# A change to a kernel

A Trainium2 kernel in raw Bass. Each change is traced through the code before it is run; then its result is given, and at the end why.

## The inputs

From the reference program:

~~~python
D_MODEL = 1024
BATCH = 1
SEQ = 512
DEPTH = 1
DEC_BATCH = 1
DEC_SEQ = 2048
PAST_LEN = 128
N_MEM = 256
BRANCH_W = 512
N_BRANCH = 3
EPS = 1e-6
GLA_HEADS = 4
GLA_DK = 64
GLA_DV = 128
GLA_RANK = 16
GLA_TAU = 16.0
GLA_CHUNK = 64
GLA_Q = GLA_HEADS * GLA_DK
GLA_V = GLA_HEADS * GLA_DV
DIFF_HEADS = 4
DIFF_HD = 64
DIFF_DV = 2 * DIFF_HD
DIFF_QK = DIFF_HEADS * 2 * DIFF_HD
DIFF_V = DIFF_HEADS * DIFF_DV
Q_BLOCK = 128
CROSS_HEADS = 4
CROSS_HD = 128
CROSS_Q = CROSS_HEADS * CROSS_HD
SPLITS = (GLA_Q, GLA_Q, GLA_V, 2 * GLA_RANK, BRANCH_W,
          DIFF_QK, DIFF_QK, DIFF_V, BRANCH_W,
          CROSS_Q, BRANCH_W, N_BRANCH * D_MODEL)
IN_COLS = GLA_Q * 2 + GLA_V + 2 * GLA_RANK + BRANCH_W + DIFF_QK * 2 + DIFF_V + BRANCH_W + CROSS_Q + BRANCH_W + N_BRANCH * D_MODEL
kernel_name = "hybrid_gla_diffattn_memxattn_encoder"
_drawn_inputs = setup_inputs
def setup_inputs(seed: int = 0) -> dict:
    key = jax.random.key(seed)
    ks = jax.random.split(key, 17)
    f32 = jnp.float32
    nrm = lambda k, s: jax.random.normal(k, s, f32)
    return {
        "x_prompt": nrm(ks[0], (BATCH, SEQ, D_MODEL)),
        "x_sample": nrm(ks[1], (DEC_BATCH, DEC_SEQ, D_MODEL)),
        "mem_prompt": nrm(ks[2], (BATCH, N_MEM, D_MODEL)),
        "mem_sample": nrm(ks[3], (DEC_BATCH, N_MEM, D_MODEL)),
        "norm_g": 1.0 + 0.02 * nrm(ks[4], (DEPTH, D_MODEL)),
        "w_in": nrm(ks[5], (DEPTH, D_MODEL, IN_COLS)) * D_MODEL ** -0.5,
        "gla_gate_w2": nrm(ks[6], (DEPTH, 2, GLA_RANK, GLA_Q)) * GLA_RANK ** -0.5,
        "gla_gate_b": 0.1 * nrm(ks[7], (DEPTH, 2, GLA_Q)),
        "gla_norm_g": 1.0 + 0.02 * nrm(ks[8], (DEPTH, GLA_DV)),
        "diff_lambda": 0.1 * nrm(ks[9], (DEPTH, 4, DIFF_HD)),
        "diff_norm_g": 1.0 + 0.02 * nrm(ks[10], (DEPTH, DIFF_DV)),
        "mem_norm_g": 1.0 + 0.02 * nrm(ks[11], (DEPTH, D_MODEL)),
        "w_mem_kv": nrm(ks[12], (DEPTH, D_MODEL, 2 * CROSS_Q)) * D_MODEL ** -0.5,
        "w_branch": nrm(ks[13], (DEPTH, N_BRANCH, BRANCH_W, D_MODEL)) * BRANCH_W ** -0.5,
        "w_out": nrm(ks[14], (DEPTH, D_MODEL, D_MODEL)) * D_MODEL ** -0.5,
        "final_norm_g": 1.0 + 0.02 * nrm(ks[15], (D_MODEL,)),
    }
def setup_inputs(seed=0):
    import zlib
    import numpy as np
    out = dict(_drawn_inputs(seed))
    spreads = {}
    factors = {'norm_g': 3.57,
     'gla_gate_b': 4.502,
     'gla_norm_g': 8.0,
     'diff_lambda': 8.0,
     'diff_norm_g': 8.0,
     'mem_norm_g': 8.0,
     'final_norm_g': 2.859}
    for name, (base, spread) in spreads.items():
        noise = np.random.default_rng([zlib.crc32(name.encode()), seed]).standard_normal(out[name].shape)
        drawn = base * np.exp(spread * noise) if base else spread * noise
        out[name] = __import__('jax').numpy.asarray(drawn.astype(out[name].dtype))
    for name, factor in factors.items():
        out[name] = (out[name] * factor).astype(out[name].dtype)
    return out
~~~

## The kernel

This version passes the check below. Parts that the changes do not touch are left out, as marked.

~~~python
import concourse.bass as bass
from concourse import mybir
from contextlib import ExitStack
import numpy as np
FP32 = mybir.dt.float32
FP32R = mybir.dt.float32r
I32 = mybir.dt.int32
ALU = mybir.AluOpType
ACT = mybir.ActivationFunctionType
AXX = mybir.AxisListType.X
P = 128
D = 1024
KT = D // P
SEQS = (512, 2048)
TOK = sum(SEQS)
N_MEM = 256
MEM = 2 * N_MEM
ROWS = TOK + MEM
CH = 512
# ... lines 20 to 23 left out
GV = 128
RANK = 16
TAU = 16.0
W = 512
N_FEAT = 16
GQ_BLOCK, GK_BLOCK, DQ_BLOCK, DK_BLOCK, CQ_BLOCK = 0, 2, 4, 8, 12
# ... lines 30 to 42 left out
class Mem:
# ... lines 44 to 46 left out
    def sb(self, name, shape, dtype=FP32, side="left"):
        return self.ctx.enter_context(self.nc.sbuf_tensor(f"{self.phase}_{name}", shape, dtype, side=side))
    def ps(self, name, shape):
        return self.ctx.enter_context(self.nc.psum_tensor(f"{self.phase}_{name}", shape, FP32))
    def sem(self, name):
        s = self.nc.alloc_semaphore(f"{self.phase}_{name}")
        self.allocated.append(s)
        return s
    def block(self, used, last=False):
        def clear():
            used.extend(self.allocated)
            if last:
                self.nc.clear_and_free_semaphores(used)
                used.clear()
                self.nc.all_engine_barrier()
        self.ctx.callback(clear)
        return self.ctx.enter_context(self.nc.Block())
    def sems(self, name, n):
        return [self.sem(f"{name}{i}") for i in range(n)]
def rows(ap, start, n):
    return ap[bass.ds(start, n), :]
def block3(ap, i):
    return ap[bass.ds(i, 1)].rearrange("o p k c -> p (o k) c")
class Early:
    RAW = 4
    def __init__(self, nc, ctx):
        m = Mem(nc, ctx, "early")
        self.raw = m.sb("raw", [P, self.RAW, KT, P])
        self.glr = m.sb("glr", [4 * RANK + 1, 2, P])
        self.decay_w = m.sb("decay_w", [4 * RANK + 1, 2 * H * GK])
        self.w_in = [m.sems(f"w_in_{which}", self.RAW) for which in ("forward", "backward")]
        self.glr_in = m.sems("glr_in", 2)
        self.decay_in = m.sem("decay_in")
        self.ones_ready = m.sem("ones_ready")
    def load_w(self, sp, which, w_zg, units):
        for u, (_, n) in enumerate(units[:self.RAW]):
            sp.dma_start(self.raw[:, u], w_zg[n]).then_inc(self.w_in[which][u], 16)
    def load_gates(self, sp, narrowT, w2):
        sp.dma_start(self.decay_w[:, :], w2).then_inc(self.decay_in, 16)
        for j in range(2):
            sp.dma_start(self.glr[0:4 * RANK, j], narrowT[0:4 * RANK, j * P:(j + 1) * P]).then_inc(self.glr_in[j], 16)
class Ahead:
    HD, KC, TMAX = 64, 512, max(SEQS)
    KS = TMAX // KC
    def __init__(self, nc, ctx, featT, featT_lo, alibi_dram):
        m = Mem(nc, ctx, "ahead")
        self.table = m.sb("table", [P, 2 * self.TMAX - P], side="right")
        self.k = m.sb("k", [P, self.KS, 2, self.KC], FP32R, side="right")
        self.q_high = m.sb("q_high", [P, 2, 2, CH], FP32R, side="right")
        self.q_low = m.sb("q_low", [P, 2, 2, CH], FP32R, side="right")
        self.k_in, self.q_in = m.sems("k_in", self.KS), m.sems("q_in", 2)
        self.table_in = m.sem("table_in")
        self.semaphores = m.allocated
        self.featT, self.featT_lo, self.alibi = featT, featT_lo, alibi_dram[:, ALIBI_MID - (self.TMAX - P):ALIBI_MID + self.TMAX]
        self.near = slice(self.TMAX - SEQS[0], self.TMAX - P + SEQS[0])
    def load_k(self, sp, s, h, cols, c):
        HD = self.HD
        for i in range(2):
            for half, dram, first_block in ((c % 2, self.featT, DK_BLOCK), (1 - c % 2, self.featT_lo, DK_BLOCK - DQ_BLOCK)):
                sp.dma_start(self.k[HD * half:HD * (half + 1), s, i].bitcast(FP32), dram[first_block + h, HD * i:HD * (i + 1), cols]).then_inc(self.k_in[s], 16)
    def load_q(self, sp, b, h, tok):
        HD = self.HD
        for i in range(2):
            rows_of = slice(HD * i, HD * (i + 1))
            for half in range(2):
                on = slice(HD * half, HD * (half + 1))
                sp.dma_start(self.q_high[on, b, i].bitcast(FP32), self.featT[DQ_BLOCK + h, rows_of, tok]).then_inc(self.q_in[b], 16)
                sp.dma_start(self.q_low[on, b, i].bitcast(FP32), self.featT_lo[h, rows_of, tok]).then_inc(self.q_in[b], 16)
    def load_near(self, sp):
        sp.dma_start(self.table[:, self.near], self.alibi[:, self.near]).then_inc(self.table_in, 16)
    def load_far(self, sp):
        sp.dma_start(self.table[:, :self.near.start], self.alibi[:, :self.near.start]).then_inc(self.table_in, 16)
        sp.dma_start(self.table[:, self.near.stop:], self.alibi[:, self.near.stop:]).then_inc(self.table_in, 16)
class Chain:
    def __init__(self, engine, semaphore, base=0):
        self.engine, self.semaphore, self.base, self.n = engine, semaphore, base, 0
    def __call__(self, instruction):
        self.n += 1
        instruction.then_inc(self.semaphore, 1)
        self.engine.wait_ge(self.semaphore, self.base + self.n)
RSQRT_STEPS = 11
def rsqrt(step, dve, out, v, tmp):
    step(dve.tensor_scalar(tmp.bitcast(I32), v.bitcast(I32), 1, None, ALU.logical_shift_right))
    step(dve.tensor_scalar(out.bitcast(I32), tmp.bitcast(I32), -1.0, float(0x5F3759DF), ALU.mult, ALU.add))
    for _ in range(3):
        step(dve.tensor_tensor(tmp, out, out, ALU.mult))
        step(dve.scalar_tensor_tensor(tmp, tmp, -0.5, v, ALU.mult, ALU.mult))
        step(dve.scalar_tensor_tensor(out, tmp, 1.5, out, ALU.add, ALU.mult))
def rsqrt_by_psum(step, dve, out, v, tmp):
    step(dve.tensor_scalar(tmp.bitcast(I32), v.bitcast(I32), 1, None, ALU.logical_shift_right))
    step(dve.tensor_scalar(out.bitcast(I32), tmp.bitcast(I32), -1.0, float(0x5F3759DF), ALU.mult, ALU.add))
    for _ in range(3):
        step(dve.scalar_tensor_tensor(tmp, v, -0.5, out, ALU.mult, ALU.mult))
        step(dve.tensor_tensor(tmp, tmp, out, ALU.mult))
        step(dve.scalar_tensor_tensor(out, tmp, 1.5, out, ALU.add, ALU.mult))
def product3(pe, out, a_hi, a_lo, b_hi, b_lo, first, last):
    pe.matmul(out, a_hi, b_hi, start=first, stop=False)
    pe.matmul(out, a_hi, b_lo, start=False, stop=False)
    return pe.matmul(out, a_lo, b_hi, start=False, stop=last)
def phase_project(nc, used, h, early, w_zg, w2, ident, x_all, gains, ident_dram, w_stream, w_narrow, w_values, w_mem, w_mem_values, hT_hi, hT_lo, featT, featT_lo, narrowT, values,
                  memkT, mem_v):
    with ExitStack() as ctx:
        m = Mem(nc, ctx, "proj")
        HD = 64
        BANKS, TT, COLS, SLOTS, OUTS, NC = 4, CH // P, W // P, 2, 3, TOK // CH
# ... lines 152 to 159 left out
        first_unit = [min(u for u, x in enumerate(units) if x[1] == c) for c in range(NC + 1)] + [len(units)]
# ... lines 161 to 165 left out
        stream_units = [u for u, x in enumerate(units) if x[0] == "stream"]
        stream_pieces = [n for n, x in enumerate(pieces) if x[0] == "stream"]
        piece_of = {u: n for u, n in zip(stream_units, stream_pieces)}
        order_of = {n: i for i, n in enumerate(stream_pieces)}
        split_at = {}
        for n, x in enumerate(pieces):
# ... lines 172 to 208 left out
        def in_parts(u):
            kind, c, i, _ = units[u]
            return kind == "stream" and c < MEMC and DQ_BLOCK <= i < CQ_BLOCK
        part_units = [u for u in range(len(units)) if in_parts(u)]
        narrow_units = [u for u, x in enumerate(units) if x[0] == "narrow"]
# ... lines 214 to 223 left out
        def split_into(n):
# ... lines 225 to 227 left out
            if kind == "values":
                cols = slice(col * P, (col + 1) * P)
                return wv_hi[:, i, :, cols], wv_lo[:, i, :, cols]
# ... lines 231 to 235 left out
        def _(sp):
# ... lines 237 to 259 left out
            for c in range(NC):
                for s in range(STREAM):
                    load_piece(RESIDENT + c * STREAM + s)
                    if s in (0, 1, 7, 8):
                        load_x((c + 1) * TT + (0, 1, 7, 8).index(s))
# ... lines 265 to 271 left out
        def _(act):
# ... lines 273 to 289 left out
            def store_h(c):
                cols = slice(c * CH, (c + 1) * CH)
                act.wait_ge(hi_ready, TT * (c + 1))
                act.dma_start(hT_hi[:, :, cols].rearrange("k p t -> p k t"), h_hi[:, c % 2].bitcast(FP32)).then_inc(h_stored[c % 2], 16)
                act.wait_ge(lo_ready, TT * (c + 1))
                act.dma_start(hT_lo[:, :, cols].rearrange("k p t -> p k t"), h_lo[:, c % 2].bitcast(FP32)).then_inc(h_stored[c % 2], 16)
            def store_low(u):
                _, c, i, _ = units[u]
                n = part_units.index(u)
                act.wait_ge(low_out, n + 1)
                act.dma_start(featT_lo[i - DQ_BLOCK, :, c * CH:(c + 1) * CH], out_lo[:, n % 2].bitcast(FP32)).then_inc(low_stored[n % 2], 16)
            def evacuate(u):
                kind, c, i, t = units[u]
                act.wait_ge(unit_done, u + 1)
                if u >= OUTS:
                    act.wait_ge(stored[u % OUTS], 16 * (u // OUTS))
                    if in_parts(u - OUTS):
                        act.wait_ge(low_out, part_units.index(u - OUTS) + 1)
                if in_parts(u):
                    scale = HD ** -0.5 / SLOPES[i - DQ_BLOCK] if i < DK_BLOCK else 1.0
                    act.activation(out[:, u % OUTS].bitcast(FP32R), acc[:, u % BANKS], ACT.Copy, scale=scale).then_inc(evacuated, 1)
                else:
                    filled = slice(0, 2 * NR if kind == "narrow" else P)
# ... lines 313 to 316 left out
                tok = slice(c * CH + t * P, c * CH + (t + 1) * P)
                cols = slice(c * CH, (c + 1) * CH)
                if kind == "narrow":
                    dst = narrowT[:, cols]
                elif kind == "values":
                    dst = mem_v[t * P:(t + 1) * P, :] if c == MEMC else values[i][tok, :]
                else:
                    dst = memkT[i] if c == MEMC else featT[i, :, cols]
# ... lines 325 to 338 left out
            for u, (kind, c, i, t) in enumerate(units):
# ... lines 340 to 360 left out
        def _(dve):
# ... lines 362 to 375 left out
            def low(n):
                c, t = divmod(n, TT)
                dve.wait_ge(hi_ready, n + 1)
                for j in range(2):
                    half = slice(4 * j, 4 * j + 4)
# ... lines 381 to 391 left out
            def low_part(u):
                i, n = units[u][2], part_units.index(u)
                scale = HD ** -0.5 / SLOPES[i - DQ_BLOCK] if i < DK_BLOCK else 1.0
# ... lines 395 to 400 left out
            low(0)
            norm(1)
            for n in range(1, TT):
                if n + 1 < TT:
                    norm(n + 1)
                low(n)
            for u, (kind, c, i, t) in enumerate(units):
# ... lines 408 to 415 left out
                if c < NC and 0 <= j < TT and r == 3:
                    low((c + 1) * TT + j)
# ... lines 418 to 427 left out
        def _(pe):
# ... lines 429 to 435 left out
            def first_product():
                tok = slice(0, P)
                pe.wait_ge(hi_ready, 1)
                for half in range(2):
                    cols = slice(half * CH // 2, (half + 1) * CH // 2)
                    pe.wait_ge(hi_resident, (half + 1) * COLS // 2)
                    for k in range(KT):
                        pe.matmul(acc[:, 0, cols], h_hi[:, 0, k, tok], wv_hi[:, 0, k, cols], start=half == 0 and k == 0, stop=False)
# ... lines 444 to 450 left out
            def product(u):
                kind, c, i, t = units[u]
                b = c % 2
                if u >= BANKS:
                    pe.wait_ge(evacuated, u - BANKS + 1)
                    if in_parts(u - BANKS):
                        pe.wait_ge(low_out, part_units.index(u - BANKS) + 1)
# ... lines 458 to 476 left out
                for k in range(KT):
                    if kind == "values":
                        tok = slice(t * P, (t + 1) * P)
# ... lines 480 to 487 left out
            for u, (kind, c, i, t) in enumerate(units):
# ... lines 489 to 500 left out
def gla_matrices():
    sums = np.zeros((2, P, 2, P), np.float32)
# ... lines 503 to 505 left out
    for n, half in enumerate(LEVELS):
        block, odd = x // half, (x // half) % 2 == 1
        pairs[0, n] = odd & (s // half == block - 1)
    sums[1] = sums[0, ::-1, :, ::-1]
    pairs[1] = pairs[0, :, ::-1, ::-1]
    picked = np.zeros((P, 2, len(LEVELS), P // 2), np.int32)
    for d in range(2):
        for n, half in enumerate(LEVELS):
# ... lines 514 to 516 left out
    half = LEVELS[n]
# ... lines 518 to 520 left out
class Dense:
    RAW, WEIGHTS, OUTS, PER = Early.RAW, 3, 2, 3 * KT
    def __init__(self, m, h, early, which, held, hT_hi, hT_lo, w_zg, zg, units, targets, silu, banks):
        self.dram = hT_hi, hT_lo, w_zg, zg
# ... lines 525 to 528 left out
        self.first_of = [min(u for u, (c, _) in enumerate(units) if c == chunk) for chunk in self.chunks] + [len(units)]
# ... lines 530 to 545 left out
    def place(self, u):
        c, n = self.units[u]
        return c, n, self.chunks.index(c)
    def load_h(self, sp, index):
        hT_hi, hT_lo, _, _ = self.dram
        c, b = self.chunks[index], index % self.buffers
        cols = slice(c * CH, (c + 1) * CH)
        if index >= self.buffers:
            sp.wait_ge(self.unit_done, self.first_of[index - self.buffers + 1])
        for k in range(KT):
            sp.dma_start(self.h_hi[:, b, k].bitcast(FP32), hT_hi[k][:, cols]).then_inc(self.h_in[b], 16)
            sp.dma_start(self.h_lo[:, b, k].bitcast(FP32), hT_lo[k][:, cols]).then_inc(self.h_in[b], 16)
    def load_w(self, sp, u):
# ... lines 559 to 561 left out
        sp.dma_start(self.raw[:, u % self.RAW], self.dram[2][self.place(u)[1]]).then_inc(self.w_in[u % self.RAW], 16)
    def store(self, sp, u):
        c, n, _ = self.place(u)
        sp.wait_ge(self.evacuated, u + 1)
        sp.dma_start(self.dram[3][n, :, c * CH:(c + 1) * CH], self.out[:, u % self.OUTS]).then_inc(self.out_stored[u % self.OUTS], 16)
    def begin_transfers(self, sp):
        for index in range(self.held, self.buffers):
            self.load_h(sp, index)
    def transfers(self, sp, slot):
        for u in self.ended[slot]:
            self.load_w(sp, u + self.RAW)
            self.store(sp, u)
            if u + 1 in self.first_of:
                index = self.first_of.index(u + 1) - 1 + self.buffers
                if index < len(self.chunks):
                    self.load_h(sp, index)
# ... lines 578 to 606 left out
    def low(self, pool, u):
# ... lines 608 to 612 left out
    def products_until(self, pe, count):
        high = 2 * KT
        while self.emitted < count:
            u, i = divmod(self.emitted, self.PER)
            if u:
                k, part = divmod(i, 3)
            else:
                k, part = divmod(i, 2) if i < high else (i - high, 2)
            c, n, index = self.place(u)
            s, b = u % self.WEIGHTS, index % self.buffers
            if i == 0:
# ... lines 624 to 629 left out
                if u in self.first_of and index >= self.held:
                    loads = sum(i % self.buffers == b for i in range(self.held, index + 1))
# ... lines 632 to 634 left out
            a = (self.w_hi, self.w_hi, self.w_lo)[part][:, s, k]
            x = (self.h_hi, self.h_lo, self.h_hi)[part][:, b, k]
# ... lines 637 to 640 left out
def spread_over(total, shares, repeats):
    shares = shares * repeats
    return [total * sum(shares[:i + 1]) // sum(shares) for i in range(len(shares))]
def phase_gla_forward(nc, used, h, early, ident, featT, narrowT, w2, v_dram, sums_dram, picked_dram, diag_dram,
                      o_dram, qb_dram, kb_dram, decb_dram, hT_hi, hT_lo, w_zg, zg):
    with ExitStack() as ctx:
        m = Mem(nc, ctx, "glaf")
        S, PAIRS, NL = 2, H // 2, len(LEVELS)
# ... lines 649 to 665 left out
        sums = m.sb("sums", [P, 2, 2 * P], FP32R)
# ... lines 667 to 708 left out
        def group_of(j):
            return sum(j >= first for first in FIRSTS) - 1
        def head_rows(h):
            return slice(GK * (h % 2), GK * (h % 2 + 1))
# ... lines 713 to 717 left out
        def _(sp):
            def load_tile(j):
                b, tok = j % S, slice(j * P, (j + 1) * P)
                if j >= S:
                    sp.wait_ge(delta_done, j - S + 1)
                sp.dma_start(qk[:, b], featT[0:4, :, tok].rearrange("n p t -> p n t")).then_inc(qk_in[b], 16)
# ... lines 724 to 743 left out
        def _(pool):
            for u in range(dense.count):
                dense.low(pool, u)
        @block.tensor
        def _(pe):
            def levels(j, d, first, last):
                pe.wait_ge(picked_done, j * PK + 1 + d * NL + first)
                for n in range(first, last):
# ... lines 752 to 775 left out
            for j in range(N):
# ... lines 777 to 781 left out
                for d in range(2):
                    for a in range(PAIRS):
                        for n, half in enumerate((L_hi, L_lo)):
# ... lines 785 to 812 left out
                for a in range(PAIRS):
                    cols = slice(a * GV, (a + 1) * GV)
                    for h in (2 * a, 2 * a + 1):
                        pe.matmul(o_ps[:, h % 2, cols], att[:, h % 2, a], v[:, b, h], start=True, stop=False)
                    for h in (2 * a, 2 * a + 1):
                        r = head_rows(h)
                        done = pe.matmul(o_ps[:, h % 2, cols], Q[r, 0, a, INTER - 1], state[r, a], start=False, stop=True)
# ... lines 820 to 826 left out
        def _(act):
# ... lines 828 to 837 left out
            def ends(j, d):
# ... lines 839 to 846 left out
                for y, kind in enumerate((LAST, INTER)):
# ... lines 848 to 864 left out
            for j in range(N):
                b, slot, tok = j % S, j * PER, slice(j * P, (j + 1) * P)
# ... lines 867 to 905 left out
        def _(dve):
# ... lines 907 to 918 left out
            def spans(j, d):
# ... lines 920 to 922 left out
                for n, half in enumerate(LEVELS):
# ... lines 924 to 981 left out
def phase_gla_backward(nc, used, h, early, ahead, ident, v_dram, o_dram, qb_dram, kb_dram, decb_dram, gain_dram, item_hi, item_lo, hT_hi, hT_lo, w_zg, zg):
    with ExitStack() as ctx:
        m = Mem(nc, ctx, "glab")
        S, L, PAIRS = 2, 3, H // 2
# ... lines 986 to 1025 left out
        def group_of(n):
            return sum(n >= first for first in FIRSTS) - 1
        def head_rows(h):
            return slice(GK * (h % 2), GK * (h % 2 + 1))
        @block.sync
        def _(sp):
            def load_tile(n):
                b, tok = n % L, slice(order[n] * P, (order[n] + 1) * P)
# ... lines 1034 to 1042 left out
            def load_z(n):
                if n >= S:
                    sp.wait_ge(gated, n - S + 1)
                tok = slice(order[n] * P, (order[n] + 1) * P)
                sp.dma_start(z[:, n % S], zg[0:H, :, tok].rearrange("h p t -> p h t")).then_inc(z_in[n % S], 16)
            def store(n):
                b, tok = n % S, slice(order[n] * P, (order[n] + 1) * P)
                sp.wait_ge(out_ready, n + 1)
                for half, dram in ((out_hi, item_hi), (out_lo, item_lo)):
                    sp.dma_start(dram[0:H, :, tok].rearrange("h p t -> p h t"), half[:, b].bitcast(FP32)).then_inc(stored[b], 16)
# ... lines 1053 to 1056 left out
            for n in range(N):
# ... lines 1058 to 1065 left out
                if n == N // 2:
                    ahead.load_q(sp, 0, 0, slice(0, CH))
                if n == N // 2 + 2:
                    ahead.load_k(sp, 0, 0, slice(0, CH), 0)
                if n == N // 2 + 4:
                    ahead.load_near(sp)
# ... lines 1072 to 1077 left out
        def _(pool):
            for u in range(dense.count):
                dense.low(pool, u)
# ... lines 1081 to 1166 left out
        def _(act):
            dense.high(act, 0)
            act.preload_act_table(ACT.Sigmoid)
            def sigmoid(n):
                b = n % S
                act.wait_ge(z_in[b], 16 * (n // S + 1))
                if n >= S:
                    act.wait_ge(z_silu, n - S + 1)
                act.activation(sig[:, b].rearrange("p h t -> p (h t)"), z[:, b].rearrange("p h t -> p (h t)"), ACT.Sigmoid).then_inc(z_sig, 1)
            def take(n):
                b = n % S
                act.wait_ge(gated, n + 1)
                if n >= S:
                    act.wait_ge(stored[b], 32 * (n // S))
                act.activation(out_hi[:, b].rearrange("p h t -> p (h t)"), prod[:, b].rearrange("p h t -> p (h t)"), ACT.Copy).then_inc(out_high, 1)
            for u in range(1, dense.WEIGHTS):
                dense.high(act, u)
            for n in range(N):
                dense.copies(act, 2 * n - 1)
                dense.copies(act, 2 * n)
                sigmoid(n)
                if n:
                    take(n - 1)
            dense.copies(act, 2 * N - 1)
            take(N - 1)
def phase_diff(nc, used, ahead, front, ident, v_dram, lambda_dram, gain_dram, zg, item_hi, item_lo):
    with ExitStack() as ctx:
        m = Mem(nc, ctx, "diff")
        HD, G, LAG, TMAX, KC, SLOTS = 64, 4, 5, max(SEQS), 512, 3
        WIDE, PARTS = 2 * KC, 2
        heads = [(sum(SEQS[:g]), T, h) for g, T in enumerate(SEQS) for h in range(H)]
        groups = [(n, first + c * CH) for n, (first, T, h) in enumerate(heads) for c in range(T // CH)]
        first_group = [min(i for i, (n, _) in enumerate(groups) if n == head) for head in range(len(heads))] + [len(groups)]
        NG = len(groups)
        TURNS = NG * G
        units = [heads[n][1] // KC for n, _ in groups]
        chunks_before = [G * sum(units[:i]) for i in range(NG + 1)]
        def score_units(T):
            return 2 * -(-T // WIDE)
        scores_before = [G * sum(score_units(heads[n][1]) for n, _ in groups[:i]) for i in range(NG + 1)]
        KS = TMAX // KC
        keys = [(n, c) for n, (_, T, _) in enumerate(heads) for c in range(T // KC)]
        k, q_high, q_low, table = ahead.k, ahead.q_high, ahead.q_low, ahead.table
        p = front.p
        v = m.sb("v", [P, 2, TMAX // P, P])
        a = m.sb("a", [P, 2, G, TMAX])
        aT = m.sb("aT", [P, 2, G * P])
        outT = m.sb("outT", [P, G * P])
        sq = m.sb("sq", [P, G * P])
        diag = m.sb("diag", [P, G, P])
        y = m.sb("y", [P, G * P])
        z = m.sb("z", [P, 2, G * P])
        out_hi, out_lo = (m.sb(f"out_{s}", [P, 2, G * P], FP32R) for s in ("hi", "lo"))
        ones = m.sb("ones", [P, P])
        gain = m.sb("gain", [P, 1])
        lam_in = m.sb("lam_in", [P, 2, 2, HD])
        lam_products = m.sb("lam_products", [P, 2, HD])
        lam = m.sb("lam", [P, 6])
        mx = m.sb("mx", [P, SLOTS, 2, TMAX // WIDE])
        neg_max = m.sb("neg_max", [P, SLOTS, 2])
        sums = m.sb("sums", [P, 4, G, 2])
        inverse = m.sb("inverse", [P, SLOTS])
        ratio = m.sb("ratio", [P, SLOTS])
        stat = m.sb("stat", [P, 4, G])
        s_ps = m.ps("s_ps", [P, 2, PARTS, KC])
        t_ps = m.ps("t_ps", [P, 2, G * P])
        oT_ps = m.ps("oT_ps", [P, G * P])
        n_ps = m.ps("n_ps", [P, G * P])
        lam_sem, gain_in = (m.sem(n) for n in ("lam_sem", "gain_in"))
        k_in, q_in, table_in = ahead.k_in, ahead.q_in, ahead.table_in
        m.allocated += ahead.semaphores
        v_in = m.sems("v_in", 2)
        ones_ready = m.sem("ones_ready")
        lam_steps = m.sem("lam_steps")
        lam_exp = m.sem("lam_exp")
        scores_done = m.sem("scores_done")
        biased = m.sem("biased")
        max_steps = m.sem("max_steps")
        p_ready = m.sem("p_ready")
        ratio_steps = m.sem("ratio_steps")
        near_done = m.sem("near_done")
        far_scaled = m.sem("far_scaled")
# ... lines 1249 to 1259 left out
        y_ready = m.sem("y_ready")
        gated = m.sem("gated")
        gain_ready = m.sem("gain_ready")
        out_high = m.sem("out_high")
        out_ready = m.sem("out_ready")
        stored = m.sems("stored", 2)
        block = m.block(used, last=True)
        NORM_STEPS = 2 + RSQRT_STEPS
        class Turn:
            def __init__(self, t):
                self.n, self.live = t, t < TURNS
                self.g = t // G
                self.slot, self.j = t % SLOTS, t % G
                if self.live:
                    self.head, self.t0 = groups[self.g]
                    self.first, self.T, self.h = heads[self.head]
                    self.tile = (self.t0 - self.first) // P + self.j
                    self.units = score_units(self.T)
                    self.c0 = scores_before[self.g] + self.j * self.units
                    self.width = min(self.T, WIDE)
                    self.opens_group = self.j == 0
                    self.opens_head = self.opens_group and self.g == first_group[self.head]
        class Old:
            def __init__(self, t):
                self.g, self.quarter = (t - LAG) // G, (t - LAG) % G
                self.head = groups[self.g][0]
                self.nk = heads[self.head][1] // P
                self.units = units[self.g]
                self.k0 = chunks_before[self.g] + self.quarter * self.units
        def old_of(t):
            return Old(t) if LAG <= t < TURNS + LAG else None
        def closing(t):
            g = (t - LAG) // G - 1
            return g if (t - LAG) % G == 0 and 0 <= g < NG else None
        LAST = TURNS + LAG + 1
        @block.sync
        def _(sp):
            def load_k(n):
                head, c = keys[n]
                first, T, h = heads[head]
                s, cols = n % KS, slice(first + c * KC, first + (c + 1) * KC)
                if n >= KS:
                    old, oc = keys[n - KS]
                    sp.wait_ge(scores_done, scores_before[first_group[old + 1]] - score_units(heads[old][1]) + 2 * (oc // PARTS) + 2)
                ahead.load_k(sp, s, h, cols, c)
            def load_q(g):
                head, t0 = groups[g]
                b, h = g % 2, heads[head][2]
                if g >= 2:
                    sp.wait_ge(scores_done, scores_before[g - 1])
                ahead.load_q(sp, b, h, slice(t0, t0 + CH))
            def load_v(head):
                first, T, h = heads[head]
                b = head % 2
                if head >= 2:
                    sp.wait_ge(values_done, chunks_before[first_group[head - 1]])
                sp.dma_start(v[:, b, 0:T // P], v_dram[first:first + T, h * P:(h + 1) * P].rearrange("(n p) v -> p n v", p=P)).then_inc(v_in[b], 16)
            def load_z(g):
                head, t0 = groups[g]
                if g >= 2:
                    sp.wait_ge(gated, g - 1)
                sp.dma_start(z[:, g % 2], zg[H + heads[head][2], :, t0:t0 + CH]).then_inc(z_in[g % 2], 16)
            def store(g):
                head, t0 = groups[g]
                sp.wait_ge(out_ready, g + 1)
                for half, dram in ((out_hi, item_hi), (out_lo, item_lo)):
                    sp.dma_start(dram[H + heads[head][2], :, t0:t0 + CH], half[:, g % 2].bitcast(FP32)).then_inc(stored[g % 2], 16)
            sp.dma_start(lam_in[:, :, :, :], lambda_dram).then_inc(lam_sem, 16)
            load_k(1)
            load_q(1)
            load_v(0)
            sp.dma_start(gain[:, :], gain_dram).then_inc(gain_in, 16)
            load_k(2)
            load_k(3)
            ahead.load_far(sp)
            load_z(0)
            load_z(1)
            for g in range(NG):
                head = groups[g][0]
                if g >= 1 and g + 1 < NG:
                    load_q(g + 1)
                if g >= 3:
                    store(g - 3)
                    load_z(g - 1)
                for n in range(1, len(heads)):
                    if g == first_group[n - 1] + (n > 1):
                        load_v(n)
                if g + 1 == first_group[head + 1]:
                    for n in range(KS, len(keys)):
                        if keys[n][0] == head + 1:
                            load_k(n)
            load_z(NG - 1)
            sp.wait_ge(near_done, TURNS)
            sp.wait_ge(far_done, TURNS)
            front.load(sp)
            for g in range(NG - 3, NG):
                store(g)
            for b in range(2):
                sp.wait_ge(stored[b], NG // 2 * 32)
        @block.gpsimd
        def _(pool):
            pool.memset(ones[:, :], 1.0).then_inc(ones_ready, 1)
            def far(o):
                half = slice(o.T // 2, o.T)
                pool.wait_ge(ratio_steps, 2 * o.n + 2)
                pool.tensor_scalar(p[:, o.slot, 1, half], p[:, o.slot, 1, half], ratio[:, o.slot:o.slot + 1], None, ALU.mult).then_inc(far_scaled, 1)
                if o.g >= 2:
                    pool.wait_ge(turned, chunks_before[o.g - 1])
                pool.wait_ge(far_scaled, o.n + 1)
                pool.tensor_tensor(a[:, o.g % 2, o.j, half], p[:, o.slot, 1, half], p[:, o.slot, 0, half], ALU.add).then_inc(far_done, 1)
            def low_output(g):
                pool.wait_ge(out_high, g + 1)
                pool.tensor_tensor(out_lo[:, g % 2], y[:, :], out_hi[:, g % 2], ALU.subtract).then_inc(out_ready, 1)
            for t in range(LAST + 2):
                n = Turn(t)
                g = closing(t)
                if g is not None:
                    pool.wait_ge(norm_steps, (g + 1) * NORM_STEPS)
                    pool.wait_ge(spread, g)
                    pool.tensor_tensor(diag[:, :, :], ident[:, :].unsqueeze(1).broadcast_to([P, G, P]),
                                       stat[:, 2].unsqueeze(2).broadcast_to([P, G, P]), ALU.mult).then_inc(diag_ready, 1)
                if 1 <= t <= TURNS:
                    far(Turn(t - 1))
                if closing(t - 2) is not None:
                    low_output(closing(t - 2))
        @block.tensor
        def _(pe):
            def scores(n, c):
                unit, b = n.c0 + c, n.g % 2
                wide, i = divmod(c, 2)
                if n.opens_group and c == 0:
                    pe.wait_ge(q_in[b], 128 * (n.g // 2 + 1))
                if unit >= 2:
# ... lines 1393 to 1407 stand in the diff
                kt = o.quarter * o.units + c
                if o.quarter == 0 and c == 0:
                    pe.wait_ge(near_done, G * (o.g + 1))
                if 2 * kt >= o.nk - 1:
                    pe.wait_ge(far_done, G * (o.g + 1))
                if unit >= 2:
                    pe.wait_ge(aT_ready, unit - 1)
                for j in range(G):
                    done = pe.transpose(t_ps[:, unit % 2, j * P:(j + 1) * P], a[:, o.g % 2, j, kt * P:(kt + 1) * P], ident[:, :])
                done.then_inc(turned, 1)
            def values(o, c):
                unit = o.k0 + c
                kt = o.quarter * o.units + c
                if kt == 0:
                    if o.g == first_group[o.head]:
                        pe.wait_ge(v_in[o.head % 2], (o.head // 2 + 1) * 16)
                    pe.wait_ge(outT_ready, o.g)
                pe.wait_ge(aT_ready, unit + 1)
                pe.matmul(oT_ps[:, :], v[:, o.head % 2, kt], aT[:, unit % 2], start=kt == 0, stop=kt == o.nk - 1).then_inc(values_done, 1)
            def sum_squares(g):
                if g == 0:
                    pe.wait_ge(ones_ready, 1)
                pe.wait_ge(sq_ready, g + 1)
                pe.wait_ge(y_ready, g)
                for j in range(G):
                    done = pe.matmul(n_ps[:, j:j + 1], sq[:, j * P:(j + 1) * P], ones[:, 0:1], start=True, stop=True)
                done.then_inc(squares_summed, 1)
            def spread_scale(g):
                pe.wait_ge(diag_ready, g + 1)
                pe.matmul(n_ps[:, :], ones[:, :], diag[:, :, :].rearrange("p g c -> p (g c)"), start=True, stop=True).then_inc(spread, 1)
            for t in range(LAST + 1):
                n, o, g = Turn(t), old_of(t), closing(t)
                ku = o.units if o else 0
                nu = n.units if n.live else 0
                opens = ku and o.quarter == 0
                if opens:
                    for c in range(min(2, nu)):
# ... lines 1445 to 1462 left out
        def _(act):
# ... lines 1464 to 1472 left out
            def exponentials(o, i):
# ... lines 1474 to 1476 left out
                act.activation(p[:, o.slot, i, 0:o.T], p[:, o.slot, i, 0:o.T], ACT.Exp, bias=neg_max[:, o.slot, i:i + 1],
# ... lines 1478 to 1508 left out
        def _(dve):
# ... lines 1510 to 1517 left out
            def bias_max(n, c):
                if n.n == 0 and c == 0:
                    dve.wait_ge(table_in, 16)
                if n.opens_head and n.j == 0 and c == 0 and n.T == TMAX:
# ... lines 1522 to 1525 left out
                dve.wait_ge(scores_done, n.c0 + c + 1)
                wide, i = divmod(c, 2)
                start = TMAX - P - n.tile * P + wide * WIDE
                dve.tensor_tensor_reduce(out=p[:, n.slot, i, wide * WIDE:wide * WIDE + n.width],
                                         in0=s_ps[:, i].rearrange("p a c -> p (a c)")[:, 0:n.width],
                                         in1=table[:, start:start + n.width], scale=1.0, scalar=-3.0e38, op0=ALU.add, op1=ALU.max,
                                         accum_out=mx[:, n.slot, i, wide:wide + 1]).then_inc(biased, 1)
# ... lines 1533 to 1539 left out
            def combine(o):
                near = slice(0, o.T // 2)
# ... lines 1542 to 1592 left out
class Front:
    def __init__(self, nc, ctx, featT, kT_dram, v_dram, zg):
# ... lines 1595 to 1601 left out
        self.featT, self.kT_dram, self.v_dram, self.zg = featT, kT_dram, v_dram, zg
    def load_q(self, sp, c):
        sp.dma_start(self.q[:, c % 2], self.featT[CQ_BLOCK:CQ_BLOCK + H, :, c * CH:(c + 1) * CH].rearrange("h p t -> p h t")).then_inc(self.q_in[c % 2], 16)
    def load_z(self, sp, c):
        sp.dma_start(self.z[:, c % 2], self.zg[2 * H:3 * H, :, c * CH:(c + 1) * CH].rearrange("h p t -> p h t")).then_inc(self.z_in[c % 2], 16)
    def load_memory(self, sp, g):
        rows_of = slice(g * N_MEM, (g + 1) * N_MEM)
# ... lines 1609 to 1616 left out
def phase_cross(nc, used, front, ident, items, item_hi, item_lo):
    with ExitStack() as ctx:
        m = Mem(nc, ctx, "cross")
        HD, MT, SLOTS, LAG = P, N_MEM // P, 4, 3
        SCALE = HD ** -0.5
# ... lines 1622 to 1630 left out
        s_ps = m.ps("s_ps", [P, 2, H, N_MEM])
        t_ps = m.ps("t_ps", [P, MT, H * P])
        o_ps = m.ps("o_ps", [P, 2, CH])
        scores_done = m.sem("scores_done")
# ... lines 1635 to 1649 left out
        def _(sp):
            def store(c):
                for h in range(H):
                    sp.wait_ge(out_ready, c * H + h + 1)
                    for half, dram in ((out_hi, item_hi), (out_lo, item_lo)):
                        sp.dma_start(dram[2 * H + h, :, c * CH:(c + 1) * CH], half[:, c % 2, h].bitcast(FP32)).then_inc(stored[c % 2], 16)
            items.load_w(sp)
            items.load(sp, 0, 2 * H)
            for c in range(2, NC):
                sp.wait_ge(scores_done, TT * (c - 1))
# ... lines 1660 to 1671 left out
        def _(pe):
            def scores(n):
# ... lines 1674 to 1680 left out
                for h in range(H):
                    done = pe.matmul(s_ps[:, n % 2, h], q[:, c % 2, h, t * P:(t + 1) * P], kT[:, sequence(n), h], start=True, stop=True)
                done.then_inc(scores_done, 1)
# ... lines 1684 to 1691 left out
            def values(c):
# ... lines 1693 to 1695 left out
                for h in range(H):
# ... lines 1697 to 1699 left out
                    for k in range(MT):
                        done = pe.matmul(o_ps[:, unit % 2], v[:, sequence(c * TT), k, h * HD:(h + 1) * HD], pT[:, c % 2, k, h], start=k == 0, stop=k == MT - 1)
# ... lines 1702 to 1710 left out
        def _(act):
            act.preload_act_table(ACT.Exp)
            def exponentials(n):
# ... lines 1714 to 1718 left out
                for h in range(H):
                    done = act.activation(p[:, n % SLOTS, h], s_ps[:, n % 2, h], ACT.Exp, bias=neg_max[:, n % 2, h:h + 1], scale=SCALE,
# ... lines 1721 to 1745 left out
        def _(dve):
            def maximum(n):
                dve.wait_ge(scores_done, n + 1)
# ... lines 1749 to 1751 left out
                step(dve.tensor_reduce(top[:, n % 2], s_ps[:, n % 2], AXX, ALU.max))
# ... lines 1753 to 1777 left out
            for n in range(N + LAG + 1):
# ... lines 1779 to 1786 left out
                if 0 <= n - N // 2 < items.SPLIT:
                    items.low(dve, n - N // 2)
# ... lines 1789 to 1793 left out
class Items:
    RAW, SLOTS, SPLIT = 4, 4, 3
    def __init__(self, nc, ctx, item_hi, item_lo, w_br):
        m = Mem(nc, ctx, "items")
        self.raw = m.sb("raw", [P, self.RAW, W // P, P], side="right")
        self.w_in = m.sems("w_in", self.RAW)
        self.w_hi, self.w_lo = (m.sb(f"w_{s}", [P, self.SLOTS, W // P, P], FP32R, side="right") for s in ("hi", "lo"))
        self.hi_split, self.lo_split = m.sem("hi_split"), m.sem("lo_split")
        self.w_br = w_br
        self.hi, self.lo = (m.sb(f"br_{s}", [P, 3 * H, CH], FP32R, side="right") for s in ("hi", "lo"))
        self.arrived = m.sems("arrived", 3 * H)
        self.dram = item_hi, item_lo
# ... lines 1806 to 1811 left out
    def low(self, dve, u):
# ... lines 1813 to 1815 left out
    def load(self, sp, first, last):
        for n in range(first, last):
            for half, dram in zip((self.hi, self.lo), self.dram):
                sp.dma_start(half[:, n].bitcast(FP32), dram[n, :, 0:CH]).then_inc(self.arrived[n], 16)
def phase_merge(nc, used, items, x_all, zg, item_hi, item_lo, w_br, w_o, final_gain, y):
    with ExitStack() as ctx:
# ... lines 1822 to 1865 left out
        def _(sp):
            def load_item(c, n):
                cols = slice(c * CH, (c + 1) * CH)
                sp.wait_ge(unit_done, c * PER - NB + n // WT + 1)
                sp.dma_start(br_hi[:, n].bitcast(FP32), item_hi[n, :, cols]).then_inc(item_in[n], 16)
                sp.dma_start(br_lo[:, n].bitcast(FP32), item_lo[n, :, cols]).then_inc(item_in[n], 16)
# ... lines 1872 to 1980 left out
        def _(pe):
# ... lines 1982 to 1993 left out
            def outputs(c):
                if c == 0:
                    pe.wait_ge(wo_low, KT)
                for t in range(TT):
                    n = c * TT + t
                    tok = slice(t * P, (t + 1) * P)
                    if n >= 2:
                        pe.wait_ge(squared, n - 1)
                    for d in range(KT):
                        if t == 0:
                            pe.wait_ge(me_ready, c * KT + d + 1)
                        for half in range(NH):
                            cols = slice(half * CH, (half + 1) * CH)
                            done = product3(pe, y_ps[:, t % 2, cols], me_hi[:, d, tok], me_lo[:, d, tok], wo_hi[:, d, cols], wo_lo[:, d, cols],
# ... lines 2008 to 2014 left out
        def _(dve):
# ... lines 2016 to 2045 left out
            for c in range(NC):
                for r in range(PER):
# ... lines 2048 to 2051 left out
                    if u + AHEAD < UNITS:
                        items.low(dve, u + AHEAD)
# ... lines 2054 to 2065 left out
def build(nc, x_all, gains, w_stream, w_glr, w_values, w_mem, w_mem_values, w2, gla_sums, gla_picked, gla_diag,
# ... lines 2067 to 2070 left out
    featT_lo = scratch("featT_lo", 2 * H, P, TOK)
    featT, glrT = scratch("featT", N_FEAT, P, TOK), scratch("glrT", 4 * RANK, TOK)
# ... lines 2073 to 2078 left out
    with ExitStack() as ctx:
# ... lines 2080 to 2082 left out
        with ExitStack() as ahead_ctx:
            with ExitStack() as gla_ctx:
# ... lines 2085 to 2087 left out
                phase_project(nc, used, h, early, w_zg, w2, ident_tile, x_all, gains, ident, w_stream, w_glr, w_values, w_mem, w_mem_values, hT_hi, hT_lo,
                              featT, featT_lo, glrT, [gla_v, diff_v], memkT, mem_v)
                phase_gla_forward(nc, used, h, early, ident_tile, featT, glrT, w2, gla_v, gla_sums, gla_picked, gla_diag, gla_o, qb, kb, decb,
                                  hT_hi, hT_lo, w_zg, zg)
                ahead = Ahead(nc, ahead_ctx, featT, featT_lo, alibi)
                phase_gla_backward(nc, used, h, early, ahead, ident_tile, gla_v, gla_o, qb, kb, decb, gla_gain, item_hi, item_lo, hT_hi, hT_lo, w_zg, zg)
            front = Front(nc, front_ctx, featT, memkT, mem_v, zg)
            phase_diff(nc, used, ahead, front, ident_tile, diff_v, lambdas, diff_gain, zg, item_hi, item_lo)
        Mem(nc, ctx, "right").sb("margin", [P, 352], side="right")
# ... lines 2097 to 2109 left out
def layout(x_prompt, x_sample, mem_prompt, mem_sample, norm_g, w_in, gla_gate_w2, gla_gate_b, gla_norm_g,
           diff_lambda, diff_norm_g, mem_norm_g, w_mem_kv, w_branch, w_out, final_norm_g):
    w, at = w_in[0], OFFSETS
    w2 = np.zeros((4 * RANK + 1, 2, H * GK), w.dtype)
    for d in range(2):
        for part in range(2):
            w2[(2 * part + d) * RANK:(2 * part + d + 1) * RANK, d] = gla_gate_w2[0, d]
        w2[4 * RANK, d] = gla_gate_b[0, d]
    sums, picked = gla_matrices()
# ... lines 2119 to 2153 left out
~~~

## The check

Each version is built for the chip and then run in the instruction-level simulator with its race detector on. The run must end, and the outputs must be finite and agree with the reference within bounds. A version can fail by a data race, a semaphore race, a deadlock, NaN or inf, wrong values, a read of memory that it has not written, or a refusal by the build. The simulator fills memory that was never written with NaN and refuses most reads of bytes that still belong to an earlier tile.

## Change 1, to the kernel above

~~~diff
--- before.py
+++ after.py
@@ -1393,15 +1393,16 @@
                     pe.wait_ge(biased, unit - 1)
                 cols = slice(n.j * P, (n.j + 1) * P)
                 parts = range(n.width // KC)
-                for part in parts:
-                    key = keys.index((n.head, wide * PARTS + part))
-                    if n.opens_head and i == 0:
+                if n.opens_head and i == 0:
+                    for part in parts:
+                        key = keys.index((n.head, wide * PARTS + part))
                         pe.wait_ge(k_in[key % KS], 64 * (key // KS + 1))
-                    pe.matmul(s_ps[:, i, part], q_high[:, b, i, cols], k[:, key % KS, i], start=True, stop=False)
-                for part in parts:
-                    key = keys.index((n.head, wide * PARTS + part))
-                    on = slice(HD * part, HD * (part + 1))
-                    done = pe.matmul(s_ps[:, i, part], q_low[on, b, i, cols], k[on, key % KS, i], start=False, stop=True)
+                for pair, (queries_of, low_keys) in enumerate(((q_high, False), (q_high, True), (q_low, False))):
+                    for part in parts:
+                        key = keys.index((n.head, wide * PARTS + part))
+                        half = (part + low_keys) % 2
+                        on = slice(HD * half, HD * (half + 1))
+                        done = pe.matmul(s_ps[:, i, part], queries_of[on, b, i, cols], k[on, key % KS, i], start=pair == 0, stop=pair == 2)
                 done.then_inc(scores_done, 1)
             def transposes(o, c):
                 unit = o.k0 + c
~~~

### Trace

1. The diff has one hunk, in `scores(n, c)` of the tensor block of `phase_diff`.
- The `k_in` waits move into their own loop over `parts`, ahead of the matmuls. Semaphore: `k_in[key % KS]`, value `64 * (key // KS + 1)`.
- One 128-row matmul plus one 64-row matmul per part become three 64-row matmuls per part, `pair` outside and `part` inside. Buffers: `q_high`, `q_low`, `k`. PSUM: `s_ps[:, i, part]`. New index: `half`; `on` is now taken from it. Flags: `start=pair == 0`, `stop=pair == 2`.
- `done.then_inc(scores_done, 1)` now sits on the pair 2 matmul of the last part.

2. Contents of the operands. `load_k` loops over `((c % 2, self.featT, DK_BLOCK), (1 - c % 2, self.featT_lo, DK_BLOCK - DQ_BLOCK))`. For key chunk c the high keys lie in partition half `c % 2` and the low keys in the other half. `load_q` writes the same 64 rows into both halves of `q_high` and of `q_low`. The chunk is `c = wide * PARTS + part` with `PARTS = 2`, so `c % 2 == part`. The old code formed q_hi·k_hi + q_hi·k_lo in the 128-row matmul, then q_lo·k_hi on half `part`.

3. Is the sum the same? `half = (part + low_keys) % 2` gives:
- part 0: pair 0 on rows 0-63 (q_hi·k_hi), pair 1 on rows 64-127 (q_hi·k_lo), pair 2 on rows 0-63 (q_lo·k_hi);
- part 1: pair 0 on rows 64-127 (k_hi), pair 1 on rows 0-63 (k_lo), pair 2 on rows 64-127 (k_hi).

The three terms match the old ones. Both operands take the same `on`, so they start on the same partition, 0 or 64. They are SBUF FP32R, lhsT [64, 128] and rhs [64, 512], and the output is 512 fp32 columns, one bank. `load_q` and `load_k` write all of these bytes under the same names before the `q_in` and `k_in` waits pass.

4. The moved waits. `load_k` issues 2 × 2 DMAs of 16, which is 64 per load. `load_q` issues 8 of 16, matching `128 * (n.g // 2 + 1)`. `keys` holds heads 0-3 with one chunk each (keys 0-3) and heads 4-7 with four each (keys 4-19), with `KS = 4`.
- First turn: head 0, key 0, `k_in[0] >= 64`.
- Head 4: wide 0 waits for keys 4 and 5 on slots 0 and 1 at 128; wide 1 waits for keys 6 and 7 on slots 2 and 3 at 128.
- Head 7, wide 1: keys 18 and 19, slots 2 and 3, 320.

The values and the condition are the old ones. Can the earlier wait for part 1 close a cycle? The reload waits on `scores_done` counts of the head whose key held the slot before: key 5 waits for units of head 1, which the tensor queue issued long before. Only one matmul without an increment stood between the old and new positions of the wait, so no increment is held back.

5. Banks and accumulation bits. `s_ps` is `[P, 2, PARTS, KC]` with `KC = 512`, so each `(i, part)` is 2048 bytes, a bank of its own. `t_ps` takes 2 banks and `oT_ps` and `n_ps` one each, 8 in all and unchanged. The `start` of part 1 clears only its own bank, so part 0's open group keeps its bits. Each bank sees `start` once, on pair 0, over all 128 output partitions. The other-engine guard `pe.wait_ge(biased, unit - 1)` still precedes the first write.

6. Neighbours on the tensor engine. The matmuls now run on 64-row tiles. The Trainium skill, "TensorE: Matmul & The Clock Gate", states that matmuls start and end in program order, but that matmuls on distinct row groups run concurrently, starting about 4 ns apart. The Trainium skill, "PSUM — Partial Sum Buffer", states that different row tiles may not write one bank at the same time and that software must synchronise them. It adds that two such writes into one bank and quadrant raise the collision error. Question: do two row tiles now write one bank with no wait between them?

7. First turn, `t = 0`: head 0, `T = 512`, `width = min(512, 1024) = 512`, `parts = range(1)`. For `c = 0` (wide 0, i 0) the queue holds:
- M1: rows 0-63 into `s_ps[:, 0, 0]`, start;
- M2: rows 64-127 into `s_ps[:, 0, 0]`;
- M3: rows 0-63 into `s_ps[:, 0, 0]`, stop, `then_inc(scores_done, 1)`.

M1 and M2 are adjacent, use different row tiles, and write the same bank on all four quadrants over 512 columns. No `wait_ge` or `then_inc` stands between them, since the waits all precede the `pair` loop and the only increment follows M3. In-order start and end does not keep them apart: M2 may begin while M1 still streams its 512 columns. M2 and M3 form a second such pair. This occurs in every unit of heads 0-3: 16 turns of 2 units.

8. Why the old order escaped this. For one part it issued a full 128-row matmul and then a rows 0-63 matmul into the bank. The second needs array rows that the first occupies, so the row groups are not distinct. For two parts the two 64-row matmuls went to different banks, `part` 0 and 1. No bank received writes from both 64-row tiles.

9. A middle and the last turn, `T = 2048`, `width = 1024`, two parts, banks A (part 0) and B (part 1). The order is: tile 0 to A, tile 64 to B, tile 64 to A, tile 0 to B, tile 0 to A, tile 64 to B. Adjacent matmuls use different banks. Here the third matmul (tile 64, A) follows the second on its own tile, so the interleave gives separation by queue order only. No semaphore orders them, though. The interleave degenerates for one part, which is the case met first.

10. Remaining places. The increment stays on a matmul, the last issued, and matmuls finish in order, so `scores_done` still covers all writes. It rises once per unit, so the waits in `bias_max`, `load_k` and `load_q` keep their values. No SBUF or PSUM allocation grows. The diff removes no wait.

11. Weighing. Values, flags, semaphore counts and operand legality close in steps 3, 4, 5 and 10. The fault left is in step 7: back-to-back writes from row tiles 0 and 64 into one PSUM bank with no synchronisation. It is present on every schedule, at the first score unit of `phase_diff`. A refusal at build is conceivable, but no printed line shows such a check in raw Bass. The forecast is a PSUM bank conflict between M1 and M2, reported as a data race.

Verdict before the run: it fails with a data race (chance of passing: 22 in 100).

### Result

The version failed with a data race.

~~~text
PsumBankConflict: PSUM bank conflict (core 0): PE WRITE(diff_s_ps) and the earlier PE WRITE(diff_s_ps) both use PSUM bank 0, partitions 0-31, and nothing orders them: the earlier instruction is PE instruction #9613 and engine PE is only synchronized with PE instructions through #9612. PSUM collision: two Tensor Engine matmuls from different row tiles (stationary operands at SBUF partitions 0 and 64, tiling mode 64x128) write the same PSUM bank quadrant (partitions 0-127 and 0-127) without ordering. The PE array runs different row tiles of one tiling mode concurrently; on trn2 this is NRT error 1004 (PSUM_COLLISION) at 4 or more fp32 columns per matmul and silently wrong sums at 1-2 columns.
Prior Instruction I-21379 :  PE Matmult wait:S[ahead_k_in0]>=64 out=[dt.float32@diff_s_ps_set:[[2048, 128], [1, 512]]] in=[dt.float32r@ahead_k_set:[[4096, 64], [1, 512]], dt.float32r@ahead_q_high_set:[[2048, 64], [1, 128]]] start_tensor_calc=True stop_tensor_calc=False tile_size=(64, 128) tile_position=(0, 0) 
Current Instruction I-21380 :  PE Matmult out=[dt.float32@diff_s_ps_set:[[2048, 128], [1, 512]]] in=[dt.float32r@ahead_k_set+262144:[[4096, 64], [1, 512]], dt.float32r@ahead_q_high_set+131072:[[2048, 64], [1, 128]]] start_tensor_calc=False stop_tensor_calc=False tile_size=(64, 128) tile_position=(64, 0) 
~~~

## Trying a fix

Step 7 found this fault: instructions #9613 (rows 0-63, waiting for `ahead_k_in0` at 64) and the current one at tile position (64, 0) are its M1 and M2 into bank 0. This repair orders successive pairs; a completion count between pairs also covers step 9's unsemaphored two-part case.

~~~diff
--- before.py
+++ after.py
@@ -1246,4 +1246,5 @@
         ratio_steps = m.sem("ratio_steps")
         near_done = m.sem("near_done")
+        pair_done = m.sem("pair_done")
         far_scaled = m.sem("far_scaled")
         far_done = m.sem("far_done")
@@ -1399,4 +1400,6 @@
                         pe.wait_ge(k_in[key % KS], 64 * (key // KS + 1))
                 for pair, (queries_of, low_keys) in enumerate(((q_high, False), (q_high, True), (q_low, False))):
+                    if pair:
+                        pe.wait_ge(pair_done, 2 * unit + pair)
                     for part in parts:
                         key = keys.index((n.head, wide * PARTS + part))
@@ -1404,4 +1407,6 @@
                         on = slice(HD * half, HD * (half + 1))
                         done = pe.matmul(s_ps[:, i, part], queries_of[on, b, i, cols], k[on, key % KS, i], start=pair == 0, stop=pair == 2)
+                    if pair < 2:
+                        done.then_inc(pair_done, 1)
                 done.then_inc(scores_done, 1)
             def transposes(o, c):
~~~

Pairs 0 and 1 each add one, so unit u waits for 2u + 1 and 2u + 2, and no bank sees two row tiles without a wait. Within a pair the parts use different banks. The last count is 576, below the 1280 of `q_in`. Every increment precedes its wait in the tensor queue, so no cycle arises. The risk is one more semaphore against the 256 on the core, of which some are reserved, since left-out allocations hide the total. Chance of passing: 86 in 100.

The patched version passed the check.

The run confirms that the new waits order the row tiles and that one more semaphore fits; the patched version was not run on a chip. The patch cures the fault in one-part and two-part units, with no print showing another place to mend. Within a unit no pair begins before the pair ahead of it has ended; the two parts of one pair stay unordered, in different banks. The waits for 2u + 1 and 2u + 2 also need `scores` to be called in the order of `unit`, which partly rests on lines left out; the run that passed agrees with it. The count 576 holds if `H` is 4.

## Why change 1 failed

The rule: two matmuls from different row tiles of one tiling mode may not write one PSUM bank quadrant unordered. The message states it, and so does the Trainium skill, "PSUM — Partial Sum Buffer". At 512 columns a chip would be harmed too: error 1004 by both sources (not run).

The kernel before the change wrote each bank twice per unit, first with a 128-row matmul, and each bank saw one 64-row tile.

The trace in hindsight. The forecast was right. Step 7 decided it. Step 9's "separation by queue order" for two parts was never tested alone: the first run stopped at the first unit, and the patched version puts a wait between the pairs there too. Nothing run shows that the design fits two parts. Step 11's doubt about a refusal at build is settled: the kernel built. Step 7's count of 16 turns and step 4's key numbers, though not the reported pair, rest on `H = 4`, whose definition is left out but is implied by `N_FEAT = 16` and the block offsets.

To carry over. When matmuls on only some of the 128 rows write one PSUM bank, as after the split of a 128-row matmul, list the operands' start partition and the tiling mode for every write to each bank quadrant, and look for a wait or an explicit drain between two writes from different row tiles of one tiling mode. Do it for the smallest trip count too, where an interleave over banks collapses and two row tiles meet with no semaphore between them.
